# A change to a kernel

A Trainium2 kernel in raw Bass. Each change is traced through the code before it is run; then its result is given, and at the end why.

## The inputs

From the reference program:

~~~python
D_MODEL = 1024
BATCH = 1
SEQ = 512
DEPTH = 1
MIX_WIDTH = D_MODEL
ATTN_WIDTH = D_MODEL // 2
GDN_WIDTH = MIX_WIDTH - ATTN_WIDTH
DIFF_HEAD_DIM = 128
DIFF_QK_DIM = DIFF_HEAD_DIM // 2
DIFF_HEADS = ATTN_WIDTH // DIFF_HEAD_DIM
ATTN_BLOCK = 128
GDN_HEAD_DIM = 128
GDN_HEADS = GDN_WIDTH // GDN_HEAD_DIM
CONV_WIDTH = 4
GDN_CHUNK = 64
IN_COLS = 3 * ATTN_WIDTH + 4 * GDN_WIDTH + 2 * GDN_HEADS
N_KEYS = 128
N_EXPERTS = N_KEYS * N_KEYS
PEER_HEADS = 8
PEER_TOPK = 16
PEER_KEY_DIM = 256
PEER_HALF = PEER_KEY_DIM // 2
PEER_BLOCK = 128
MOD_CHUNKS = 6
NORM_EPS = 1e-6
NEG_INF = -1e30
kernel_name = "hymba_diffattn_gdn_peer_layer"
_drawn_inputs = setup_inputs
def setup_inputs(seed: int = 0) -> dict:
    key = jax.random.key(seed)
    ks = jax.random.split(key, 24)
    D = D_MODEL
    def nrm(k, shape, scale):
        return jax.random.normal(k, shape, jnp.float32) * scale
    dt = jnp.exp(jax.random.uniform(ks[10], (DEPTH, GDN_HEADS), jnp.float32,
                                    minval=math.log(1e-3), maxval=math.log(1e-1)))
    return {
        "x": nrm(ks[0], (BATCH, SEQ, D), 1.0),
        "c": nrm(ks[1], (BATCH, D), 1.0),
        "w_mod": nrm(ks[2], (DEPTH, D, MOD_CHUNKS * D), 0.5 * D ** -0.5),
        "b_mod": nrm(ks[3], (DEPTH, MOD_CHUNKS * D), 0.01),
        "pre_mix_gain": 1.0 + nrm(ks[4], (DEPTH, D), 0.02),
        "post_mix_gain": 1.0 + nrm(ks[5], (DEPTH, D), 0.02),
        "pre_ffn_gain": 1.0 + nrm(ks[6], (DEPTH, D), 0.02),
        "post_ffn_gain": 1.0 + nrm(ks[7], (DEPTH, D), 0.02),
        "w_in": nrm(ks[8], (DEPTH, D, IN_COLS), D ** -0.5),
        "conv_w": nrm(ks[9], (DEPTH, CONV_WIDTH, 3 * GDN_WIDTH), CONV_WIDTH ** -0.5),
        "a_log": jnp.log(jax.random.uniform(ks[11], (DEPTH, GDN_HEADS), jnp.float32,
                                             minval=1.0, maxval=16.0)),
        "dt_bias": dt + jnp.log(-jnp.expm1(-dt)),
        "lambda_q1": nrm(ks[12], (DEPTH, DIFF_QK_DIM), 0.1),
        "lambda_k1": nrm(ks[13], (DEPTH, DIFF_QK_DIM), 0.1),
        "lambda_q2": nrm(ks[14], (DEPTH, DIFF_QK_DIM), 0.1),
        "lambda_k2": nrm(ks[15], (DEPTH, DIFF_QK_DIM), 0.1),
        "attn_norm_gain": 1.0 + nrm(ks[16], (DEPTH, DIFF_HEAD_DIM), 0.02),
        "gdn_norm_gain": 1.0 + nrm(ks[17], (DEPTH, GDN_HEAD_DIM), 0.02),
        "w_out": nrm(ks[18], (DEPTH, MIX_WIDTH, D), MIX_WIDTH ** -0.5),
        "w_query": nrm(ks[19], (DEPTH, D, PEER_HEADS * PEER_KEY_DIM), D ** -0.5),
        "sub_keys": nrm(ks[20], (DEPTH, PEER_HEADS, 2, N_KEYS, PEER_HALF), PEER_HALF ** -0.5),
        "expert_down": nrm(ks[21], (DEPTH, N_EXPERTS, D), D ** -0.5),
        "expert_up": nrm(ks[22], (DEPTH, N_EXPERTS, D), D ** -0.5),
    }
def setup_inputs(seed=0):
    import zlib
    import numpy as np
    out = dict(_drawn_inputs(seed))
    spreads = {}
    factors = {'post_ffn_gain': 8.0, 'lambda_q2': 4.591, 'gdn_norm_gain': 3.018}
    for name, (base, spread) in spreads.items():
        noise = np.random.default_rng([zlib.crc32(name.encode()), seed]).standard_normal(out[name].shape)
        drawn = base * np.exp(spread * noise) if base else spread * noise
        out[name] = __import__('jax').numpy.asarray(drawn.astype(out[name].dtype))
    for name, factor in factors.items():
        out[name] = (out[name] * factor).astype(out[name].dtype)
    return out
~~~

## The kernel

This version passes the check below. Parts that the changes do not touch are left out, as marked.

~~~python
import math
from contextlib import ExitStack
import concourse.bass as bass
from concourse import mybir
F32 = mybir.dt.float32
F32R = mybir.dt.float32r
BF16 = mybir.dt.bfloat16
I32 = mybir.dt.int32
U32 = mybir.dt.uint32
ALU = mybir.AluOpType
ACT = mybir.ActivationFunctionType
AX_X = mybir.AxisListType.X
P = 128
D = 1024
SEQ = 512
KD = D // P
NB = SEQ // P
H = 4
# ... lines 19 to 21 left out
NCH = SEQ // CH
# ... lines 23 to 30 left out
N_TILES = 128
T_VA, T_Z, T_KQ, T_GDN, T_OUT, T_QUERY = 0, 4, 8, 16, 28, 36
SLOT0 = T_KQ + 2
N_MOD = 48
T_DOWN = 52
T_UP = T_DOWN + N_TILES
T_ALL = T_UP + N_TILES
RAW = 4
SPLIT = 2
AHEAD = RAW + 2
WSLOT = 4
BEST = (3, 25, 57, 89)
NG = NB - 1
TD = NG * P
ROWS = 8
PICKS = PH * TOPK
APICK = 8
MGROUP = 16
DOWN_BANK = (6, 7, 4, 5)
GATE_TILE = 116
GATE_BANK = (4, 0)
ASQ_STEPS = (1, 4, 7, 8)
CELLS = N_TILES * P * TD
SGROUP = 8
# ... lines 55 to 61 stand in the diff
FINISH = (3, 0, 1, 2)
def mod_order(m):
    half, r = divmod(m, 24)
    return (3 * half + r % 2, r // 2) if r < 16 else (3 * half + 2, r - 16)
def build(nc, x, c, mod_tiles, mod_bias_col, gain_cols, in_tiles,
          ba_w, conv_col, a_log, dt_bias, lambdas, head_gain_cols, out_tiles, query_tiles, keys_t,
          expert_tiles, out):
    act_dram = nc.dram_tensor("act_scratch", (N_TILES, P, SEQ), F32).ap()
    gate_flat = nc.dram_tensor("gate_scratch", (CELLS + NG * P * PICKS,), F32).ap()
    gate_dram = gate_flat[0:CELLS].rearrange("(n p t) -> n p t", n=N_TILES, p=P)
    x1_dram = nc.dram_tensor("x1_scratch", (NB, P, D), F32).ap()
    with ExitStack() as ctx:
        def sem(name):
            return ctx.enter_context(nc.semaphore(name))
        cursor = [17408]
        def at(name, shape, dt, offset=None):
            size = 2 if dt == BF16 else 4
            for n in shape[1:]:
                size *= n
            offset = cursor[0] if offset is None else offset
            cursor[0] = offset + (size + 31) // 32 * 32
            assert cursor[0] <= 229344, (name, cursor[0])
            return nc.alloc_sbuf_tensor_at(name, shape, dt, offset=offset)
# ... lines 85 to 99 left out
        act_hi = at("act_hi", [P, KD, SEQ], F32R)
        act_lo = at("act_lo", [P, KD, SEQ], F32R)
# ... lines 102 to 105 left out
        modx = at("modx", [P, 4, D], F32, phase)
        l2r = at("l2r", [P, 8, SEQ], F32, phase)
        modr = at("modr", [P, 8, D], F32)
# ... lines 109 to 111 left out
        kq = cursor[0]
        kaT = at("kaT", [P, H, SEQ], F32)
        qaT = at("qaT", [P, H, SEQ], F32)
        osq = at("osq", [P, NB * D], F32, kq)
        va_at = cursor[0]
        va = at("va", [P, NB, 512], F32)
        zs = at("zs", [P, NB, 512], F32)
        k_at = cursor[0] + 4 * SEQ * 4
        qkvT = at("qkvT", [P, 12, SEQ], F32)
        u = at("u", [P, NB, 512], F32, cursor[0] - 4 * SEQ * 4)
        t_base = cursor[0]
        Tm = at("Tm", [P, NB, 512], F32)
        TT = at("TT", [P, NB, 512], F32)
        PM = at("PM", [P, NB, 512], F32)
# ... lines 126 to 133 left out
        vbeta = at("vbeta", [P, NB, 512], F32, after_t)
        c_row = at("c_row", [P, D], F32, after_t + D * 4)
        masks = at("masks", [P, 10, P], F32)
        state = at("state", [P, 512], F32)
        vnew = at("vnew", [P, 512], F32)
        ones = at("ones", [P, P], F32, cursor[0] - 512 * 4)
        mrow = at("mrow", [P, 576], F32, cursor[0] + 3 * P * 4)
        gsm = at("gsm", [P, 288], F32)
        baw = at("baw", [P, KD, 8], F32)
        modcol = at("modcol", [P, 6, KD], F32)
        gcol = at("gcol", [P, 2, KD], F32)
        baT = at("baT", [8, SEQ], F32, kq + 2 * H * SEQ * 4 - SEQ * 4)
        baw_hi = at("baw_hi", [P, KD, 8], F32R, after_t + 2048)
        baw_lo = at("baw_lo", [P, KD, 8], F32R)
        xij = at("xij", [P, 2, P], I32, after_t)
        whi_x = at("whi_x", [P, 2, D // 2], F32R, k_at - 4 * SEQ * 4)
        wlo_x = at("wlo_x", [P, 2, D // 2], F32R)
        whi_y = at("whi_y", [P, 2, D // 2], F32R, k_at + 4 * SEQ * 4)
        wlo_y = at("wlo_y", [P, 2, D // 2], F32R)
        LT = at("LT", [P, NB, 512], F32, acts)
        LM = at("LM", [P, NB, 512], F32)
# ... lines 155 to 160 stand in the diff
        def out_weights(n):
            if n % 4 >= 2:
                return ((whi_x, wlo_x), (whi_y, wlo_y))[n % 4 - 2]
            return (whi[:, n % SPLIT, :].rearrange("p (a n) -> p a n", a=2),
                    wlo[:, n % SPLIT, :].rearrange("p (a n) -> p a n", a=2))
        def o_hi(k):
            return act_hi[:, k, :] if k < 4 else act_lo[:, k - 4, :]
        def o_lo(k):
            return act_hi[:, k + 4, :] if k < 4 else act_lo[:, k, :]
        M_NOT_AFTER, M_NOT_U, M_U, M_FIRST, MT = 0, 1, 2, 3, 4
        def mask4(m):
            return masks[:, m, :].unsqueeze(1).to_broadcast([P, H, P])
        def by_head(ap):
            return ap.rearrange("p (h n) -> p h n", h=H)
        def side(ap, k, odd):
            return ap.rearrange("p (q two b) -> p q two b", two=2, b=2 << k)[:, :, odd, :]
        def odd_T(t):
            return LM[:, t, H * CJ:2 * H * CJ]
# ... lines 179 to 197 left out
        SUMS_AT = 12
        ROW_BANK = (3, 4, 5, 2)
        GRAM_BANK = (6, 0, 3, 4)
        T1_BANK = (5, 2, 3, 4)
        def g16(i):
            return gsm[:, 16 * i:16 * i + 16]
        g_last = gsm[:, 144:160]
        sums = gsm[:, 216:264]
        cum, cum_last, k_sums, q_sums = (gsm[:, 216 + 16 * i:232 + 16 * i] for i in range(4))
        o_ms = gsm[:, 176:208]
        def heads(g0):
            return o_ms.rearrange("p (b g) -> p b g", b=NB)[:, :, g0:g0 + 4]
        alog4 = gsm[:, 208:212]
        dt4 = gsm[:, 212:216]
        bank = [ctx.enter_context(nc.psum_tensor(f"bank{i}", [P, 512], F32)) for i in range(8)]
        cursor[0] = phase
        S = at("S", [P, NB, 2 * PH, P], F32)
        keys = at("keys", [P, 2 * PH, P], F32)
# ... lines 216 to 222 stand in the diff
        late = cursor[0]
        aout = at("aout", [P, 2, SEQ], F32)
        cand = at("cand", [P, PH, 256], F32)
        match = at("match", [P, PH, TOPK, TOPK], BF16)
        topf = at("topf", [P, 2 * PH, TOPK], BF16)
        best = at("best", [P, PH, TOPK], F32)
        pos = at("pos", [P, P], U32)
        posi = at("posi", [P, P], U32)
        posf = at("posf", [P, P], BF16)
        pick = at("pick", [P, 3, P], F32)
        gsum = at("gsum", [P, 2 * PH], F32)
        esp = at("esp", [P, P], F32)
        first_u = at("first_u", [P, P], U32)
        first_f = at("first_f", [P, P], F32)
        cell = at("cell", [P, P], F32)
        spare = at("spare", [P, P], F32)
        idx_cell = at("idx_cell", [P, NG, P], U32)
        merged = at("merged", [P, NG, P], F32)
# ... lines 241 to 244 left out
        a_in = at("a_in", [P, RAW, TD], F32)
        g_in = at("g_in", [P, RAW, TD], F32)
        coef = at("coef", [P, WSLOT, TD], F32)
        chi = at("chi", [P, WSLOT, TD], F32R)
        clo = at("clo", [P, WSLOT, TD], F32R)
# ... lines 250 to 262 left out
        s_hi = sem("split_hi_ready")
        s_lo = sem("split_lo_ready")
# ... lines 265 to 274 left out
        s_modu = sem("mod_used")
# ... lines 276 to 300 left out
        s_baT = sem("ba_columns")
# ... lines 302 to 310 left out
        s_sc = sem("attn_scores")
# ... lines 312 to 335 left out
        s_uw = sem("gdn_uw")
# ... lines 337 to 369 left out
        s_zm = sem("zeros_made")
        s_zst = sem("gate_cells_zeroed")
# ... lines 372 to 374 left out
        s_gin, GIN0 = s_modl[4:8], 16 * 6
        s_cf = sem("coef_ready")
        s_chi = sem("coef_hi")
        s_clo = sem("coef_lo")
        s_x1l = sem("x1_landed")
        s_idx = sem("sparse_picks_ready")
        s_asp = [sem(f"picked_acts_landed{i}") for i in range(2)]
        s_csp = sem("picked_coefs_ready")
        s_rowl = [sem(f"picked_row_pair_landed{i}") for i in range(ROWS // 2)]
        s_axpy = sem("picked_row_added")
        s_yb = sem("y_block_done")
        s_yq = sem("y_squares")
        s_yqa = sem("y_first_half_squares")
        s_ym = sem("y_mean_square")
        s_ysq = sem("y_half_squared")
        s_yr = sem("y_root")
        s_yo = [sem(f"out_ready{b}") for b in range(NB)]
        s_out = sem("out_stored")
# ... lines 393 to 400 stand in the diff
        def raw_wait(eng, n):
            eng.wait_ge(s_raw[n % RAW], 16 * (n // RAW + 1))
        block = ctx.enter_context(nc.Block())
        @block.sync
        def _(sp):
            dq = sp.dma_start
            dq(c_row[0:1, :], c.unsqueeze(0)).then_inc(s_crow, 16)
            for b in range(NB):
                dq(xn[:, b, :], x[b]).then_inc(s_x[b], 16)
            for dst, src in [(gaincol[:], gain_cols), (modbcol[:], mod_bias_col), (baw[:], ba_w)]:
                dq(dst, src).then_inc(s_c, 16)
# ... lines 412 to 419 stand in the diff
                if n >= RAW:
                    sp.wait_ge(s_lo, n - RAW + 1)
                dq(raw[:, n % RAW, :], src).then_inc(s_raw[n % RAW], 16)
            for m in range(16):
                load_mod(m)
                if m % 4 == 3:
                    for n in (m // 2 - 1, m // 2):
                        load_raw(n, in_tiles[4 * (n % 2) + n // 2])
            for dst, src in [(mrow[:, 0:48], conv_col),
                             (hgain, head_gain_cols),
                             (alog4, a_log.partition_broadcast(P)),
# ... lines 431 to 451 stand in the diff
                sp.wait_ge(s_x1[b], 1)
                dq(x1_dram[b], xn[:, b, :]).then_inc(s_x1o, 16)
            sp.wait_ge(s_hlo, 2 * KD)
            sp.wait_ge(s_x1o, 16 * NB)
            dq(keys[:], keys_t).then_inc(s_key, 16)
            for n in range(4, 16):
                load_raw(T_QUERY + n, query_tiles[n])
            for n in range(AHEAD):
                load_raw(T_DOWN + n, expert_tiles[n])
            def down_tiles(t0, count):
                with sp.Fori(0, count // 4) as i:
                    for j in range(4):
                        t = i * 4 + (t0 + j)
                        sp.wait_ge(s_act, t + 1)
                        dq(act_dram[t], aout[:, j % 2, :]).then_inc(s_ast[j % 2], 16)
                        sp.wait_ge(s_lo, t + (T_DOWN + AHEAD - RAW + 1))
                        slot = (T_DOWN + AHEAD + j) % RAW
                        dq(raw[:, slot, :], expert_tiles[t + AHEAD]).then_inc(s_raw[slot], 16)
            def gates_in(t, j):
                dq(a_in[:, j, :], act_dram[t, :, 0:TD]).then_inc(s_ain[j], 16)
                dq(g_in[:, j, :], gate_dram[t]).then_inc(s_gin[j], 16)
            down_tiles(0, 8)
            for m in range(40, N_MOD):
                load_mod(m)
            down_tiles(8, N_TILES - 12)
            sp.wait_ge(s_idx, 1)
            for r in range(2):
                sp.wait_ge(s_sct[r], 8 * PICKS * NG)
            for r in range(2):
                sp.wait_ge(s_ast[r], 16 * 4)
# ... lines 482 to 484 left out
            for r in range(2):
                sp.wait_ge(s_ast[r], 16 * (N_TILES // 2))
            def up_tile(t, j, raw_more, gates_more):
                slot = (T_UP + AHEAD + j) % RAW
                if raw_more:
                    sp.wait_ge(s_lo, t + (T_UP + AHEAD - RAW + 1))
                    dq(raw[:, slot, :], expert_tiles[t + (N_TILES + AHEAD)]).then_inc(s_raw[slot], 16)
                if gates_more:
                    sp.wait_ge(s_cf, t + RAW)
                    gates_in(t + 2 * RAW - 1, (j + RAW - 1) % RAW)
            for r in range(RAW - 1):
                sp.wait_ge(s_cf, r + 1)
                gates_in(r + RAW, r)
            with sp.Fori(0, N_TILES // 4 - 2) as i:
                for j in range(4):
                    up_tile(i * 4 + j, j, True, True)
            for b in range(NB):
                dq(x1[:, b, :], x1_dram[b]).then_inc(s_x1l, 16)
            for t in range(N_TILES - 8, N_TILES):
                up_tile(t, t % 4, t + AHEAD < N_TILES, t + 2 * RAW - 1 < N_TILES)
            for b in FINISH:
                for half in range(2):
                    if b == FINISH[-1] or half == 0:
                        sp.wait_ge(s_yo[b], half + 1)
                    if b == FINISH[-1]:
                        w = slice(half * 512, (half + 1) * 512)
                        dq(out[b][:, w], yo[:, b, w]).then_inc(s_out, 16)
                    elif half == 0:
                        dq(out[b], yo[:, b, :]).then_inc(s_out, 16)
            sp.wait_ge(s_out, 16 * (NB + 1))
        @block.gpsimd
        def _(pool):
# ... lines 517 to 526 left out
            g.iota(iotaN[:], pattern=[[1, P]], base=0, channel_multiplier=0,
                   allow_small_or_imprecise_dtypes=True)
            g.iota(tokcol, pattern=[[P, NB]], base=0, channel_multiplier=1,
                   allow_small_or_imprecise_dtypes=True)
            g.drain()
            g.affine_select(out=ident[:], in_=ident[:], compare_op=ALU.not_equal, fill=1.0, base=0,
                            pattern=[[-1, P]], channel_multiplier=1).then_inc(s_pool, 1)
            def lo(n, j):
                pool.wait_ge(s_hi, n + 1)
                g.tensor_tensor(wlo[:, j % SPLIT, :], raw[:, j % RAW, :],
                                whi[:, j % SPLIT, :].bitcast(F32), ALU.subtract).then_inc(s_lo, 1)
            def lows(t0, t1):
                with pool.Fori(0, (t1 - t0) // RAW) as i:
                    for j in range(RAW):
                        lo(i * RAW + (t0 + j), t0 + j)
            def by_head(ap):
                return ap.rearrange("p (h n) -> p h n", h=H)
            pool.wait_ge(s_lo, T_KQ)
            lo(T_KQ, T_KQ)
# ... lines 546 to 554 stand in the diff
                g.tensor_copy(odd_T(t).rearrange("p (q b) -> p q b", b=4 << k),
                              side(Tm[:, t, :], k + 1, 1)).then_inc(s_od, 1)
                if n in QG_STEPS:
                    b = QG_STEPS.index(n)
                    pool.wait_ge(s_kg, 2 * NB)
                    pool.wait_ge(s_ce, NB)
                    q = qkvT[:, 0:H, b * P:(b + 1) * P]
                    last = g.tensor_tensor(q, q, by_head(egT[:, b, :]), ALU.mult)
            last.then_inc(s_qg, 1)
            for n in range(T_OUT, T_OUT + 2):
                lo(n, n)
            pool.wait_ge(s_uw, NB)
            for c in range(NCH - 1):
                pool.wait_ge(s_st, c + 1)
                g.tensor_tensor(by_head(carried), by_head(state[:]),
                                g_last[:, 4 * c:4 * c + 4].unsqueeze(2).to_broadcast([P, H, P]),
                                ALU.mult).then_inc(s_car, 1)
            for n in range(T_OUT + 2, T_QUERY):
                pool.wait_ge(s_hi, n + 1)
# ... lines 574 to 579 stand in the diff
                                whi4[:, 2 + n, :].bitcast(F32), ALU.subtract).then_inc(s_lo, 1)
            for n in range(T_QUERY + 2, T_QUERY + 4):
                lo(n, n)
            lows(T_QUERY + 4, T_DOWN)
            for n in range(T_DOWN, T_DOWN + POOL_DOWN):
                pool.wait_ge(s_hi, n + 1)
                g.tensor_tensor(wlo4[:, n % WSLOT, :], raw[:, n % RAW, :],
                                whi4[:, n % WSLOT, :].bitcast(F32), ALU.subtract).then_inc(s_lo, 1)
# ... lines 588 to 594 stand in the diff
                        pool.wait_ge(s_mrg, (b * PICKS + k) // MGROUP + 1)
                    q = (b * PICKS + k) // SGROUP
                    if k % SGROUP == 0 and q >= 2:
                        pool.wait_ge(s_sct[q % 2], 16 * SGROUP * (q // 2))
                    paced = [FIRST_PACED + m * (LAST_PACED - FIRST_PACED) // (NG * PICKS)
                             for m in (b * PICKS + k - 1, b * PICKS + k)]
                    if paced[1] > paced[0] or (b, k) == (0, 0):
                        pool.wait_ge(s_act, paced[1])
                    g.indirect_dma_start(
                        out=gate_cells,
                        out_offset=bass.IndirectOffsetOnAxis(ap=idx_cell[:, b, k:k + 1], axis=0),
                        in_=merged[:, b, k:k + 1], in_offset=None).then_inc(s_sct[q % 2], 16)
            def gather_acts(q):
                if q >= 2:
                    pool.wait_ge(s_csp, q - 1)
                for k in range(q * APICK, (q + 1) * APICK):
                    g.indirect_dma_start(
                        out=asp[:, k:k + 1], out_offset=None, in_=act_cells,
                        in_offset=bass.IndirectOffsetOnAxis(ap=idx_act[:, k:k + 1], axis=0)
# ... lines 614 to 631 left out
        def _(act):
            sc = nc.scalar
            def hi(n):
# ... lines 635 to 641 left out
                elif n >= SPLIT:
# ... lines 643 to 715 left out
            for b in range(NB):
                sc.copy(va[:, b, :], bank[b][:]).then_inc(s_nat, 1)
# ... lines 718 to 753 left out
            for s in range(T_OUT - SLOT0):
                if s < H * NB:
                    hi(SLOT0 + s + 2)
                if SLOT0 + s < T_GDN:
                    kq_copy(SLOT0 + s)
                if s == H * NB:
                    act.wait_ge(s_oa, SUMS_AT + 1)
                    sc.activation(k_sums, k_sums, ACT.Ln, bias=eps_t).then_inc(s_l2r, 1)
                    act.wait_ge(s_l2, 1)
                    sc.activation(q_sums, bank[2][:, 0:16], ACT.Ln, bias=eps_t).then_inc(s_l2r, 1)
                if s < H * NB:
                    exps(s)
                if 1 <= s <= H * NB:
                    copy_t(s - 1)
                if s == H * NB:
                    act.wait_ge(s_used, T_OUT - 1)
                    sc.copy(v_copy[10][:], bank[T_OUT % 2][:]).then_inc(s_vc, 1)
                    hi(T_OUT)
                if s in (10, 14):
                    g = (s - 10) // 4
                    c0 = GDN_ORDER[4 * g]
                    act.wait_ge(s_conv, 4 * g + 4)
# ... lines 776 to 782 stand in the diff
                    act.wait_ge(s_silu, g + 1)
                    for n in range(c0, c0 + 4):
                        sc.activation(l2r[:, n, :], qkvT[:, n, :], ACT.Square).then_inc(s_sq, 1)
            act.wait_ge(s_gcol2, 1)
            sc.activation(g16(G_BEXP), g16(G_B), ACT.Exp)
            sc.activation(g16(G_DEC), g16(G_DEC), ACT.Exp)
            sc.activation(g_last, cum_last, ACT.Exp)
            for t in range(NB):
                act.wait_ge(s_du[0], t + 1)
                sc.activation(E[:, t, :], E[:, t, :], ACT.Exp).then_inc(s_de, 1)
            act.wait_ge(s_used, T_OUT)
            sc.copy(v_copy[11][:], bank[(T_OUT - 1) % 2][:]).then_inc(s_vc, 1)
            def first_t(t):
                act.wait_ge(s_t1, t + 1)
                sc.copy(Tm[:, t, :], bank[T1_BANK[t]][:]).then_inc(s_td, 1)
            def last_tap(m):
                act.wait_ge(s_vc, m - 9)
                c = GDN_ORDER[m]
                sc.mul(qkvT[:, c, :], v_copy[m][:], conv_w[:, c, 3:4]).then_inc(s_vtap, 1)
# ... lines 802 to 819 left out
            for n in range(6 * NB):
# ... lines 821 to 824 left out
                if n < NB:
                    sc.copy(PM[:, t, :], bank[t % 2][:]).then_inc(s_pc, 1)
                elif n < 5 * NB:
                    sc.copy(PM[0:CJ, t, 0:H * CJ], bank[t % 2][0:CJ, 0:H * CJ]).then_inc(s_pc, 1)
                else:
                    sc.copy(PM[CJ:P, t, 0:H * CJ], bank[t % 2][CJ:P, 0:H * CJ]).then_inc(s_pc, 1)
# ... lines 831 to 837 left out
                if n == VK_STEPS[0]:
                    hi(T_OUT + 1)
                if n in V_STEPS:
                    silu_v(V_STEPS.index(n))
                if n in ASQ_STEPS:
                    b = ASQ_STEPS.index(n)
                    act.wait_ge(s_oa, H * NB)
                    last = head_squares(b, 0, vbeta)
# ... lines 846 to 855 left out
            for t in range(NB):
                act.wait_ge(s_uw, t + 1)
# ... lines 858 to 886 left out
            def out_hi(n):
                raw_wait(act, n)
                if n >= T_OUT + 4:
# ... lines 890 to 892 left out
            out_hi(T_OUT + 2)
            out_hi(T_OUT + 3)
            for k in range(4, KD):
                o_rounded(k)
                if k % 2 == 0:
                    out_hi(T_OUT + 2 + k // 2)
# ... lines 899 to 902 left out
            out_hi(T_OUT + 6)
            out_hi(T_OUT + 7)
# ... lines 905 to 1004 left out
            for n, b in enumerate(FINISH):
                for half in range(2):
                    if b < NG:
                        act.wait_ge(s_yb, NB - 1 + 2 * b + half + 1)
                    elif half == 0:
# ... lines 1010 to 1017 left out
        def _(pe):
            mm = nc.tensor.matmul
            def split_wait(n):
                pe.wait_ge(s_lo, n + 1)
# ... lines 1022 to 1088 left out
            last.then_inc(s_baT, 1)
            for n in range(T_KQ, SLOT0):
# ... lines 1091 to 1097 left out
            def scores(i):
# ... lines 1099 to 1111 left out
                last.then_inc(s_sc, 1)
# ... lines 1113 to 1120 left out
            def values(i):
# ... lines 1122 to 1132 left out
                for j in range(b + 1):
                    last = mm(bank[7][:, 0:HD], pT[:, i % 2, j * P:(j + 1) * P],
                              va[:, j, h * HD:(h + 1) * HD], start=(j == 0), stop=(j == b))
# ... lines 1136 to 1171 left out
            for s in range(T_OUT - SLOT0):
                n = SLOT0 + s
# ... lines 1174 to 1178 left out
                if n == T_OUT - 1:
# ... lines 1180 to 1187 left out
                elif s == H * NB:
# ... lines 1189 to 1202 left out
            def c_rows(t):
# ... lines 1204 to 1206 left out
                elif t >= 2:
# ... lines 1208 to 1230 left out
            def level_p(n):
# ... lines 1232 to 1241 left out
                for h in range(H):
                    if k == 0:
                        last = mm(bank[t % 2][:, hs(h)], LM[:, t, hs(h)], Tm[:, t, hs(h)],
                                  start=True, stop=True)
                    else:
                        last = mm(bank[t % 2][0:CJ, cj(h)], LM[:, t, cj(h)],
                                  side(Tm[:, t, hs(h)], k, 0), start=True, stop=True)
                last.then_inc(s_pp, 1)
            def level_t(n):
# ... lines 1251 to 1258 left out
                for h in range(H):
                    if k == 0:
                        last = mm(bank[2 + t % 2][:, hs(h)], TT[:, t, hs(h)], PM[:, t, hs(h)],
                                  start=True, stop=True)
                    else:
                        last = mm(bank[2 + t % 2][:, cj(h)], TT[0:CJ, t, hs(h)], PM[0:CJ, t, cj(h)],
                                  start=True, stop=True)
                last.then_inc(s_tt, 1)
            def t_transposes(n):
# ... lines 1268 to 1276 left out
                for h in range(H):
                    if n < 4 * NB:
                        last = nc.tensor.transpose(bank[4 + t % 2][0:CJ, hs(h)], odd_T(t)[:, cj(h)], ident[:])
                    else:
                        last = nc.tensor.transpose(bank[4 + t % 2][:, hs(h)], Tm[:, t, hs(h)], ident[:])
                last.then_inc(s_tr, 1)
            def join_p(t):
# ... lines 1284 to 1286 left out
                for h in range(H):
                    last = mm(bank[t % 2][CJ:P, h * CJ:(h + 1) * CJ], LT[:, t, h * HD + CJ:(h + 1) * HD],
                              Tm[:, t, h * HD:h * HD + CJ], start=True, stop=True)
                last.then_inc(s_pp, 1)
            def join_t(t):
# ... lines 1292 to 1297 left out
                for h in range(H):
                    last = mm(bank[2 + t % 2][0:CJ, h * CJ:(h + 1) * CJ], PM[CJ:P, t, h * CJ:(h + 1) * CJ],
                              TT[CJ:P, t, h * HD + CJ:(h + 1) * HD], start=True, stop=True)
                last.then_inc(s_tt, 1)
            for n in range(6 * NB + 1):
                if n < 5 * NB:
                    level_p(n)
                elif n < 6 * NB:
# ... lines 1306 to 1308 left out
                elif n > 5 * NB:
# ... lines 1310 to 1321 left out
            for t in range(NB):
# ... lines 1323 to 1328 left out
                for h in range(H):
                    mm(bank[2 * (t % 2)][:, hs(h)], TT[:, t, hs(h)], vbeta[:, t, hs(h)], start=True, stop=True)
# ... lines 1331 to 1333 left out
                last.then_inc(s_uw, 1)
# ... lines 1335 to 1379 left out
            def out_tile(n):
                split_wait(n)
                pe.wait_ge(s_olo, 2 * (n - T_OUT) + 2)
                h, l = out_weights(n)
                for b in range(NB):
                    if n == T_OUT and b == 2:
                        pe.wait_ge(s_oc, NCH)
                    for kk in range(2):
                        k = 2 * (n - T_OUT) + kk
# ... lines 1389 to 1392 left out
            for n in range(T_OUT, T_OUT + 2):
                out_tile(n)
                for k in range(2 * (n - T_OUT) + 4, 2 * (n - T_OUT) + 6):
                    head_transposes(k)
            for n in range(T_OUT + 2, T_OUT + 4):
                out_tile(n)
            for b in range(NB):
                for q in range(4):
                    n = T_OUT + 4 + q
# ... lines 1402 to 1460 left out
            def down_tile(i, j, free):
                t = i * 4 + j
                pe.wait_ge(s_lo, t + (T_DOWN + 1))
# ... lines 1464 to 1489 left out
            def up_tile(t, j, start):
                pe.wait_ge(s_lo, t + (T_UP + 1))
# ... lines 1492 to 1505 left out
            for b in range(NG):
                for half in range(2):
                    for t in range(N_TILES - LAST, N_TILES):
                        if b == 0 and half == 0:
                            pe.wait_ge(s_lo, t + (T_UP + 1))
# ... lines 1511 to 1514 left out
        def _(dve):
# ... lines 1516 to 1540 left out
            def mod_tile(m):
                if m == 0:
                    dve.wait_ge(s_cc, 1)
                part, k = mod_order(m)
                t, landed, count = mod_slot(m)
                dve.wait_ge(landed, count)
                v.tensor_tensor_reduce(out=t, in0=t, in1=gate_f[:], scale=1.0, scalar=0.0, op0=ALU.mult,
                                       op1=ALU.add, accum_out=modcol[:, part, k:k + 1]).then_inc(s_modu, 1)
            def mod_columns(half, k0, k1):
                v.drain()
                w = slice(k0, k1)
                tt(bcol[:, half, w], modcol[:, 3 * half, w], modbcol[:, 3 * half, w], ALU.add)
                tt(acol[:, half, w], modcol[:, 3 * half + 1, w], modbcol[:, 3 * half + 1, w], ALU.add)
                v.drain()
                stt(out=acol[:, half, w], in0=acol[:, half, w], scalar=1.0, in1=gaincol[:, half, w],
                    op0=ALU.add, op1=ALU.mult).then_inc(s_cols, 1)
# ... lines 1557 to 1565 left out
            def weight_low(n):
                dve.wait_ge(s_hi, n + 1)
                tt(wlo[:, n % SPLIT, :], raw[:, n % RAW, :], whi[:, n % SPLIT, :].bitcast(F32),
                   ALU.subtract).then_inc(s_lo, 1)
# ... lines 1570 to 1577 left out
            mod_tile(0)
            mod_tile(1)
            mod_columns(0, 0, 1)
            mod_tile(2)
            low(0, 0, wk)
            mod_tile(3)
            mod_columns(0, 1, 2)
            weight_low(0)
            low(0, 1, wk)
            mod_tile(4)
            weight_low(1)
            for q in range(1, 4):
                for m in range(4 * q, 4 * q + 4):
                    if m >= 5:
                        mod_tile(m)
                    if q >= 2 and m == 4 * q + 1:
                        weight_low(2 * q - 1)
                mod_columns(0, 2 * q, 2 * q + 2)
                weight_low(2 * q)
                low(0, 2 * q, wk)
                low(0, 2 * q + 1, wk)
            weight_low(T_KQ - 1)
            dve.wait_ge(s_bas, 1)
            tt(baw_lo[:], baw[:], baw_hi[:].bitcast(F32), ALU.subtract).then_inc(s_bas, 1)
            for m in range(16, 24):
                mod_tile(m)
            gate_columns(0)
            def conv_part(n, ps, j):
                c = GDN_ORDER[n]
                o = qkvT[:, c, :]
                if j == 3:
                    return ts(o, ps, conv_w[:, c, 3:4], None, ALU.mult)
                s = 3 - j
                v.drain()
                return stt(out=o[:, s:], in0=ps[:, 0:SEQ - s], scalar=conv_w[:, c, j:j + 1],
                           in1=o[:, s:], op0=ALU.mult, op1=ALU.add)
            def conv(n):
                dve.wait_ge(s_used, T_GDN + n + 1)
                for j in (3, 2, 1, 0):
                    last = conv_part(n, bank[n % 2][:], j)
                last.then_inc(s_conv, 1)
            dve.wait_ge(s_hc, 16 * 5)
            l64 = lam_in.rearrange("p (a n) -> p a n", a=4)
            for m in range(2):
                tt(l64[:, m, :], l64[:, m, :], l64[:, 2 + m, :], ALU.mult)
            v.drain()
            v.tensor_reduce(lam[:, 0:2], l64[:, 0:2, :], AX_X, ALU.add).then_inc(s_lam, 1)
            ts(hgain[:, 0:1], hgain[:, 0:1], 1.0 - LAMBDA_INIT, None, ALU.mult)
# ... lines 1626 to 1635 stand in the diff
            ts(lam[:, 2:3], lam[:, 2:3], LAMBDA_INIT, -1.0, ALU.add, ALU.mult)
            dve.wait_ge(s_ba, 1)
            ba = bank[3][:, 0:32].rearrange("p (t c) -> p t c", t=NB)
            def th(ap):
                return ap.rearrange("p (t h) -> p t h", t=NB)
            v.tensor_copy(th(g16(G_BETA)), ba[:, :, 0:4])
            tt(th(g16(G_Y)), ba[:, :, 4:8], dt4.unsqueeze(1).to_broadcast([P, NB, H]), ALU.add)
            v.drain()
            stt(out=g16(G_AY), in0=g16(G_Y), scalar=-1.0, in1=g16(G_Y), op0=ALU.mult,
                op1=ALU.max).then_inc(s_lam, 1)
            dve.wait_ge(s_lame, 2)
            ts(g16(G_BETA), g16(G_BETA), 1.0, None, ALU.add)
            ts(g16(G_LNB), g16(G_LNB), -1.0, LOG_FLOOR, ALU.mult, ALU.max)
            stt(out=g16(G_SP), in0=g16(G_Y), scalar=0.0, in1=g16(G_SP), op0=ALU.max, op1=ALU.add)
            v.drain()
            v.reciprocal(g16(G_BETA), g16(G_BETA))
            stt(out=th(g16(G_LOG)), in0=th(g16(G_SP)), scalar=-1.0,
                in1=alog4.unsqueeze(1).to_broadcast([P, NB, H]), op0=ALU.mult, op1=ALU.mult)
            def biased(i):
# ... lines 1655 to 1660 left out
                dve.wait_ge(s_sc, i + 1)
# ... lines 1662 to 1693 left out
                tt(g16(G_DEC), cum_last, g16(G_A), ALU.subtract).then_inc(s_gcol2, 1)
            def q_column():
                dve.wait_ge(s_l2r, 2)
                stt(out=g16(G_C), in0=q_sums, scalar=-0.5, in1=cum, op0=ALU.mult, op1=ALU.add)
                v.drain()
                ts(g16(G_C), g16(G_C), math.log(HD ** -0.5), None, ALU.add).then_inc(s_gcol2, 1)
            def decay_args(out, t, row_bank, mask):
                for h in range(H):
                    w = slice(h * HD, (h + 1) * HD)
                    last = stt(out=out[:, t, w], in0=bank[row_bank][:, w],
                               scalar=g16(G_A)[:, 4 * t + h:4 * t + h + 1], in1=masks[:, mask, :],
                               op0=ALU.subtract, op1=ALU.add)
                return last
            v.drain()
            for s in range(T_OUT - SLOT0):
                if 3 <= s <= H * NB + 1:
                    attn_out(s - 3)
                if s < H * NB:
# ... lines 1712 to 1725 stand in the diff
            attn_out(H * NB - 1)
            q_column()
            def level_factors(t):
                dve.wait_ge(s_kg, t + 1)
                dve.wait_ge(s_de, t + 1)
                tt(LT[:, t, :], E[:, t, :], bank[GRAM_BANK[t]][:], ALU.mult)
            def first_level(t):
                tt(by_head(TT[:, t, :]), by_head(LT[:, t, :]), mask4(M_FIRST), ALU.mult)
            def first_inverse(t):
                tt(by_head(TT[:, t, :]), ident[:].unsqueeze(1).to_broadcast([P, H, P]),
                   by_head(TT[:, t, :]), ALU.subtract).then_inc(s_t0, 1)
            def c_args(t):
                dve.wait_ge(s_row, NB + t + 1)
                decay_args(QKT, t, 7 - t % 2, M_NOT_U).then_inc(s_du[1], 1)
            def decayed_qk(t):
                dve.wait_ge(s_ce, t + 1)
                dve.wait_ge(s_kg, NB + t + 1)
                tt(QKT[:, t, :], QKT[:, t, :], bank[7 - t % 2][:], ALU.mult).then_inc(s_vtd, 1)
# ... lines 1744 to 1764 left out
            dve.wait_ge(s_used, T_OUT)
# ... lines 1766 to 1779 left out
            def scaled_vk(t):
                dve.wait_ge(s_vt, t + 1)
                tt(by_head(vbeta[:, t, :]), by_head(bank[6][:]), bc(g16(G_BETA), t), ALU.mult)
# ... lines 1783 to 1785 left out
            def updated(n):
                k, t = divmod(n, NB)
                dve.wait_ge(s_tt, n + 1)
                if k == 0:
                    tt(Tm[:, t, :], Tm[:, t, :], bank[2 + t % 2][:], ALU.subtract).then_inc(s_tm, 1)
                else:
                    even = side(Tm[:, t, :], k, 0)
# ... lines 1793 to 1848 left out
            def o_remainder(k):
                dve.wait_ge(s_ohi, k + 1)
                stt(out=o_lo(k), in0=bank[6 + k % 2][:], scalar=hgain[:, k // 4:k // 4 + 1],
                    in1=o_hi(k).bitcast(F32), op0=ALU.mult, op1=ALU.subtract).then_inc(s_olo, 1)
            dve.wait_ge(s_uwc, NB)
            for c in range(NCH):
                dve.wait_ge(s_wS, c + 1)
                tt(vnew[:], u[:, c, :], bank[0][:], ALU.subtract).then_inc(s_vn, 1)
                if c == 0:
                    o_remainder(0)
                if c >= 1:
                    mean_squares(c - 1)
                if c < NCH - 1:
                    dve.wait_ge(s_car, c + 1)
                    dve.wait_ge(s_kv, c + 1)
                    tt(state[:], carried, bank[1][:], ALU.add).then_inc(s_st, 1)
                if c < NCH - 1:
                    o_remainder(c + 1)
                if c >= 1:
                    gated_heads(c - 1)
                if c >= 2:
                    normed_heads(c - 2)
            normed_heads(NB - 2)
# ... lines 1872 to 1879 stand in the diff
                v.drain()
                ts(rstd[:, b:b + 1], rstd[:, b:b + 1], 1.0 / D, EPS, ALU.mult, ALU.add).then_inc(s_ym, 1)
            def block_root(b):
                dve.wait_ge(s_yr, b + 1)
                v.reciprocal(rstd[:, b:b + 1], rstd[:, b:b + 1])
                v.drain()
            def y_by_gate(b, half):
                w = slice(half * 512, (half + 1) * 512)
                tt(xs2[:, b, w], bank[4 * half + b][:], gate_m[:, w], ALU.mult)
            def x1_mean(b):
                dve.wait_ge(s_ssq, 3 + b)
                ts(rx[:, b:b + 1], ssq[:, b:b + 1], 1.0 / D, EPS, ALU.mult, ALU.add).then_inc(s_msq, 1)
            def x1_root(b):
                dve.wait_ge(s_rt, 2 + b)
                v.reciprocal(rx[:, b:b + 1], rx[:, b:b + 1]).then_inc(s_rx, 1)
            for b in range(NB):
                dve.wait_ge(s_yqa, b + 1)
                y_by_gate(b, 0)
# ... lines 1898 to 1921 left out
            def splits(count):
                for _ in range(count):
                    n = split[0]
                    if n == T_DOWN + POOL_DOWN:
                        dve.wait_ge(s_lo, n)
                    dve.wait_ge(s_hi, n + 1)
                    tt(wlo4[:, n % WSLOT, :], raw[:, n % RAW, :], whi4[:, n % WSLOT, :].bitcast(F32),
                       ALU.subtract).then_inc(s_lo, 1)
# ... lines 1930 to 1963 left out
            def sparse_picks():
                ts(idx_row[:], esp[:], float(N_TILES * P), None, ALU.add)
                ts(idx_act[:], esp[:], float(SEQ), tokcol[:, NG:NB], ALU.mult, ALU.add)
                v.tensor_copy(gsp[:], pick[:, 2, :]).then_inc(s_idx, 1)
            def merge(b):
# ... lines 1969 to 1972 left out
                ts(cell[:], esp[:], float(TD), tokcol[:, b:b + 1], ALU.mult, ALU.add)
# ... lines 1974 to 1976 left out
                stt(out=spare[:], in0=spare[:], scalar=float(CELLS + b * P * (PICKS - 1)), in1=cell[:],
# ... lines 1978 to 2024 left out
            def retrieve(b):
# ... lines 2026 to 2066 left out
                else:
                    for m in range(40, N_MOD):
                        mod_tile(m)
# ... lines 2070 to 2145 left out
def kernel(**inputs):
# ... lines 2147 to 2160 left out
    A = 512
    qa, ka, va = w_in[:, 0:A], w_in[:, A:2 * A], w_in[:, 2 * A:3 * A]
# ... lines 2163 to 2166 left out
    arrays = {
# ... lines 2168 to 2173 left out
        "in_tiles": np.concatenate([natural_tiles(va), natural_tiles(z),
# ... lines 2175 to 2182 left out
        "out_tiles": natural_tiles(a["w_out"][0]),
# ... lines 2184 to 2196 left out
    return r.results[0]["out"].reshape(1, SEQ, D)
~~~

## The check

Each version is built for the chip and then run in the instruction-level simulator with its race detector on. The run must end, and the outputs must be finite and agree with the reference within bounds. A version can fail by a data race, a semaphore race, a deadlock, NaN or inf, wrong values, a read of memory that it has not written, or a refusal by the build. The simulator fills memory that was never written with NaN and refuses most reads of bytes that still belong to an earlier tile. The race detector takes semaphore waits and drains, with what follows from them, as order. Queue order serves between TensorE's matmuls and transposes, except in the row-tile case below; on another engine it does not order a compute instruction's write after an earlier compute instruction's read, whatever the distance. It also counts as data races, when nothing orders them, two engines on one PSUM bank and 32-partition quadrant, reads included; two matmuls from different row tiles of one tiling mode into one bank and quadrant; and two Pool instructions in which different Q7 cores both read or both write the same 16 partitions, the cores being counted from each operand's start partition. A wait on an engine's compute instruction covers its earlier compute instructions. Most reads of SBUF or PSUM bytes last written under another tensor's name are refused, padding included.

## Change 1, to the kernel above

~~~diff
--- before.py
+++ after.py
@@ -55,7 +55,10 @@
 FIRST_PACED, LAST_PACED = 7, 124
 POOL_DOWN = 9
 LAST = 2
-EARLY = 32
+EARLY = 28
+FILLS = 24
+FILL_FROM = 13
+LATE_SLOTS = 6
 GDN_ORDER = (4, 5, 6, 7, 0, 1, 2, 3, 8, 9, 10, 11)
 WARM = 11
 WARM_QUERY = 6
@@ -155,6 +158,9 @@
         QKT = at("QKT", [P, NB, 512], F32)
         wT = at("wT", [P, NB, 512], F32)
         egT = at("egT", [P, NB, 512], F32, cursor[0] - NB * 512 * 4)
+        zeros = vbeta
+        late_mods = [ap[:, a:a + 2, :].rearrange("p a n -> p (a n)")
+                     for ap in (Tm, PM, va) for a in (0, 2)]
         carried = vbeta[:, 0, :]
         E = vbeta
         v_copy = {10: state, 11: vnew}
@@ -216,7 +222,6 @@
         qTs = at("qTs", [P, 2, SEQ], F32)
         hfl2 = at("hfl2", [P, 4, SEQ], F32)
         modf = at("modf", [P, 8, D], F32, phase + 32 * 1024)
-        zeros = at("zeros", [P, NB * SEQ], F32, kq)
         cursor[0] = phase + 64 * 1024
         whi4 = at("whi4", [P, WSLOT, D], F32R)
         wlo4 = at("wlo4", [P, WSLOT, D], F32R)
@@ -393,8 +398,10 @@
         def mod_slot(m):
             if m < 16:
                 t = modr[:, m % 8, :]
+            elif m < EARLY:
+                t = modx[:, m % 4, :] if m % 8 < 4 else modr[:, m % 4, :]
             elif m < 40:
-                t = modx[:, m % 4, :] if m % 8 < 4 else modr[:, m % 4, :]
+                t = late_mods[(m - EARLY) % LATE_SLOTS]
             else:
                 t = modf[:, m % 8, :]
             return t, s_modl[m % 8], 16 * (m // 8 + 1)
@@ -412,8 +419,10 @@
             def load_mod(m):
                 if m == 16:
                     sp.wait_ge(s_xT, KD)
-                if 8 <= m < 40:
+                if 8 <= m < EARLY:
                     sp.wait_ge(s_modu, m - 7)
+                elif EARLY + LATE_SLOTS <= m < 40:
+                    sp.wait_ge(s_modu, m - LATE_SLOTS + 1)
                 dst, landed, _ = mod_slot(m)
                 dq(dst, mod_tiles[m]).then_inc(landed, 16)
             def load_raw(n, src):
@@ -431,21 +440,30 @@
                              (dt4, dt_bias.partition_broadcast(P)),
                              (lam_in, lambdas.partition_broadcast(P))]:
                 dq(dst, src).then_inc(s_hc, 16)
+            gate_cells = gate_flat[0:CELLS].rearrange("(p q) -> p q", p=P)
             for n in range(T_KQ, T_OUT):
-                for m in range(4 * n - 16, min(4 * n - 12, 40)):
+                for m in range(4 * n - 16, min(4 * n - 12, EARLY)):
                     load_mod(m)
                 load_raw(n, in_tiles[n if n < T_GDN else T_GDN + GDN_ORDER[n - T_GDN]])
+                if n == FILL_FROM:
+                    sp.wait_ge(s_zm, 1)
+                for q in range(max(2 * (n - FILL_FROM), 0), min(2 * (n - FILL_FROM) + 2, FILLS)):
+                    dq(gate_cells[:, q * NB * SEQ:(q + 1) * NB * SEQ],
+                       zeros[:].rearrange("p t n -> p (t n)")).then_inc(s_zst, 16)
             for n in range(4):
                 load_raw(T_OUT + n, out_tiles[n])
-            gate_cells = gate_flat[0:CELLS].rearrange("(p q) -> p q", p=P)
-            sp.wait_ge(s_zm, 1)
-            for q in range(TD * P // (NB * SEQ)):
-                dq(gate_cells[:, q * NB * SEQ:(q + 1) * NB * SEQ], zeros[:]).then_inc(s_zst, 16)
-            for n in range(4, 8):
-                load_raw(T_OUT + n, out_tiles[n])
+            load_raw(T_OUT + 4, out_tiles[4])
+            load_raw(T_OUT + 5, out_tiles[5])
+            sp.wait_ge(s_uw, NB)
+            for m in range(EARLY, EARLY + LATE_SLOTS):
+                load_mod(m)
+            load_raw(T_OUT + 6, out_tiles[6])
+            load_raw(T_OUT + 7, out_tiles[7])
             sp.wait_ge(s_on, NB)
             for b in range(NB):
                 dq(xn[:, b, :], x[b]).then_inc(s_xr, 16)
+            for m in range(EARLY + LATE_SLOTS, 40):
+                load_mod(m)
             for n in range(4):
                 load_raw(T_QUERY + n, query_tiles[n])
             for b in range(NB):
@@ -546,9 +564,9 @@
             lo(T_KQ + 1, T_KQ + 1)
             pool.wait_ge(s_lo, SLOT0 + 1)
             lo(SLOT0 + 1, SLOT0 + 1)
+            pool.wait_ge(s_baT, 1)
+            g.memset(zeros[:], 0.0).then_inc(s_zm, 1)
             lows(SLOT0 + 2, T_OUT)
-            pool.wait_ge(s_sc, H * NB)
-            g.memset(zeros[:], 0.0).then_inc(s_zm, 1)
             for n in range(4 * NB):
                 k, t = divmod(n, NB)
                 pool.wait_ge(s_tm, n + 1)
@@ -574,6 +592,7 @@
                 h, l = out_weights(n)
                 g.tensor_tensor(l[:], raw[:, n % RAW, :].rearrange("p (a n) -> p a n", a=2),
                                 h[:].bitcast(F32), ALU.subtract).then_inc(s_lo, 1)
+            pool.wait_ge(s_modu, EARLY + LATE_SLOTS + 2)
             for n in range(2):
                 pool.wait_ge(s_hi, T_QUERY + n + 1)
                 g.tensor_tensor(wlo4[:, 2 + n, :], raw[:, (T_QUERY + n) % RAW, :],
@@ -588,7 +607,7 @@
             act_cells = act_dram.rearrange("n p s -> (n p s)").unsqueeze(1)
             expert_rows = expert_tiles.rearrange("n p d -> (n p) d")
             gate_cells = gate_flat.unsqueeze(1)
-            pool.wait_ge(s_zst, 16 * TD * P // (NB * SEQ))
+            pool.wait_ge(s_zst, 16 * FILLS)
             for b in range(NG):
                 for k in range(PICKS):
                     if k % MGROUP == 0:
@@ -776,7 +795,7 @@
                     sc.activation(qkvT[:, c0:c0 + 4, :], qkvT[:, c0:c0 + 4, :],
                                   ACT.Silu).then_inc(s_silu, 1)
                     if g == 0:
-                        act.wait_ge(s_modu, 40)
+                        act.wait_ge(s_modu, EARLY)
                 if s in (11, 14):
                     g = (s - 11) // 3
                     c0 = GDN_ORDER[4 * g]
@@ -1626,10 +1645,9 @@
             dve.wait_ge(s_baT, 1)
             v.tensor_copy(baT[:], bank[2][0:8, :]).then_inc(s_bac, 1)
             for m in range(24, EARLY):
-                if m == 29:
-                    dve.wait_ge(s_lo, SLOT0)
-                    weight_low(SLOT0)
                 mod_tile(m)
+            dve.wait_ge(s_lo, SLOT0)
+            weight_low(SLOT0)
             dve.wait_ge(s_lame, 1)
             tt(lam[:, 2:3], lam[:, 0:1], lam[:, 1:2], ALU.subtract)
             v.drain()
@@ -1712,14 +1730,11 @@
                     biased(s)
                 if s == H * NB:
                     k_columns()
-                for m in range(EARLY + 2 * s, min(EARLY + 2 * s + 2, 40)):
-                    mod_tile(m)
-                if EARLY + 2 * s == 38:
-                    mod_columns(1, 0, KD)
                 if T_GDN <= SLOT0 + s < T_OUT - 2:
                     conv(SLOT0 + s - T_GDN)
                 if s < H * NB:
                     difference(s)
+            dve.wait_ge(s_zst, 16 * FILLS)
             for t in range(NB):
                 dve.wait_ge(s_row, t + 1)
                 decay_args(E, t, ROW_BANK[t], M_NOT_AFTER).then_inc(s_du[0], 1)
@@ -1872,8 +1887,16 @@
             mean_squares(NB - 1)
             gated_heads(NB - 1)
             normed_heads(NB - 1)
-            for k in range(4, KD):
-                o_remainder(k)
+            mod_tile(28)
+            o_remainder(4)
+            o_remainder(5)
+            for m in range(29, 32):
+                mod_tile(m)
+            o_remainder(6)
+            o_remainder(7)
+            for m in range(32, 40):
+                mod_tile(m)
+            mod_columns(1, 0, KD)
             def block_mean(b):
                 dve.wait_ge(s_yq, b + 1)
                 tt(rstd[:, b:b + 1], ssq2[:, 2 * b:2 * b + 1], ssq2[:, 2 * b + 1:2 * b + 2], ALU.add)
~~~

### Trace

1. The diff by hunk.
 - Constants: `EARLY` 32→28; new `FILLS` 24, `FILL_FROM` 13, `LATE_SLOTS` 6.
 - `zeros` becomes a name for `vbeta`; `late_mods` is six [P, 1024] views of Tm, PM and va; the old `zeros` at kq is removed.
 - `mod_slot`: m 28..39 go to `late_mods`.
 - `load_mod`: m 8..27 wait as before, 28..33 have no own wait, 34..39 wait `s_modu >= m-5`.
 - SP: zero fills move into the T_KQ..T_OUT loop; mods 28..33 follow `s_uw`, mods 34..39 follow the x reload.
 - Pool: memset moves up behind `s_baT`; new `s_modu >= 36` before the query lows; the `s_zst` count is written `16 * FILLS`.
 - ACT: `s_modu` 40→28.
 - DVE: tiles 24..27, then `weight_low(SLOT0)`; mod tiles leave the attention loop; new `s_zst` wait; tiles 28..39 and `mod_columns(1, 0, KD)` go around `o_remainder(4..7)`.

2. Fill count and shapes. CELLS = 128·128·384 = 6291456, so each of 128 rows has 49152 cells; 49152/2048 = 24. At n=8 the range is (0, -8), empty; n=13 gives q 0,1; n=18 gives 10,11; n=24 gives 22,23; n=25 gives (24,24), empty. That makes 24 fills and `s_zst` = 384, which both waiters ask for. vbeta flattened is [P, 2048] F32, equal to the target slice. No intermediate count is waited on, so shared increments of 16 are harmless.

3. Can SP hang on `s_zm` at n=13? Pool's memset needs `s_baT` and its own `lo(11)`. `pool.wait_ge(s_lo, SLOT0 + 1)` needs 11, which DVE's `weight_low(10)` brings after mod tiles 24..27. Those loads are issued at n=10 (range 24..28), before raw 10. Raw 11 and raw 13 are issued before the `s_zm` wait. DVE's `wait_ge(s_lo, SLOT0)` needs Pool's lows of 8 and 9, which precede the `s_baT` wait. `s_baT` is raised by PE before its T_KQ loop. No cycle appears.

4. Does the memset overwrite something live? vbeta covers after_t to after_t+8 KiB, holding xij, baw_hi, baw_lo and c_row. PE's ba matmuls finish with `last.then_inc(s_baT, 1)`, which the memset awaits. DVE's read of baw_hi precedes the tile-10 low, also awaited. gate_f's address is left out, but tiles 40..47 still read it in the down phase with no reload printed, after E and vbeta have been rewritten, so its bytes cannot lie there in a working program. Attention scratch is in left-out lines; nothing printed places any in vbeta.

5. First writer after the fills: E is vbeta, written by `decay_args(E, ...)`. `dve.wait_ge(s_zst, 16 * FILLS)` stands immediately before. Full counts mean that every source has been read and every byte landed. ACT's Exp on E waits `s_du[0]`, behind this. Names agree, since both are vbeta. Closed.

6. Are Tm, PM and va free at `s_uw >= 4`? PE's u/w matmuls take TT, made from Tm by transposes; DVE's last Tm update precedes those transposes. Pool's side copies and ACT's PM copies feed earlier PE levels and joins. va is read by `values`, earlier on PE, and written by ACT before that. One wait on PE's fourth `s_uw` covers these. Each view is two rows of 512, contiguous, 1024 = D; the DMA writes and the DVE reads use the same tensor name.

7. Slot reuse. m=28,29 take Tm; 30,31 PM; 32,33 va; 34 returns to slot 0 and waits `s_modu >= 29`, meaning that tile 28 is done. m=36 waits 31 (tile 30 done), m=39 waits 34 (tile 33 done). The in-place output of `tensor_tensor_reduce` is covered by the same increment.

8. Could two loads share a landed semaphore in flight? Load 28 shares s_modl[4] with 20, consumed before the DVE work behind `s_uw`. Load 34 follows 26; load 36 follows 28 and waits 31; load 39 follows 31 and waits 34. Loads 40..47 follow 32..39; they stand behind the down tiles, whose activations need the second modulation columns. The total stays six loads per semaphore, so GIN0 = 96 holds.

9. Late deadlock. SP: mods 28..33, then raw 34 (needs `s_lo` 31) and raw 35 (32), then `s_on`. Pool produces lows 30 and 31 after the carried loop without needing `s_modu`. DVE reaches tile 28 after `normed_heads`; `o_remainder(4)` needs ACT, whose out tiles 30..33 are loaded with low counts up to 30. SP's load 35 needs 30, so DVE's tile 29, after `o_remainder(5)`, which needs no query tile. Tiles 32 and 33 are already loaded. Pool's wait for 36 comes after all out-tile lows and needs loads 34 and 35 only, issued before any query raw. All progress.

10. Why 36, when 38 and 39 are still unread? With whi4 at phase+64 KiB, wlo4 slots 2,3 lie at phase+88..96 KiB. Counting modx/l2r 16, then modr 32, kq would be phase+48 and Tm phase+104, which misses wlo4. Lines 109 to 111 may move the cursor; with kq at phase+32 Tm would be exactly +88..96, and tiles 34,35 its last tenants, matching 36. Under the first reading va would be at +64..72, whi4 slots 0,1, first written at T_DOWN, after the FFN input and hence after tile 39. Either layout is ordered.

11. hfl2 at phase+44..52 and aout and cand from phase+96 may cover va or PM, but they are written from modulated FFN data or later. modf is loaded behind `s_act`. ACT's scratch for squaring y is left out; if it lay in PM or va it could race, yet no printed line puts it there.

12. l2r shares modx. modx now ends with tile 27, and ACT waits `s_modu` 28 before Square writes. Correct. `mod_columns(1, 0, KD)` drains before reading the accumulators, and its `s_cols` increment is still one.

13. Weighing: no certain fault is found. The riskiest new access is the DMA of late mod tiles into Tm, PM and va, closed by `sp.wait_ge(s_uw, NB)` and `s_modu >= m-5`, with Pool's wait for 36 against wlo4. What remains is hidden scratch. The forecast is a pass.

Verdict before the run: it passes the check (chance of passing: 80 in 100).

### Result

The version passed the check. It also gave the right result on a Trainium2 chip.

## Why change 1 passed

A near version failed with a data race:

~~~text
RaceCondition: Single-core race (core 0)
WRITE(wlo4_119) without proper synchronization with prior op WRITE(Tm_79) which is DVE instruction #483, but this WRITE is only synchronized with DVE instructions through #482.
Prior Instruction I-8288 : DVE TENSOR_TENSOR_REDUCE wait:S[mod_then_act_landed2]>=80 out=[dt.float32@Tm_79_set:[[2048, 128], [1, 1024]], dt.float32@modcol_98_set+29:[[48, 128], [1, 1]]] in=[dt.float32@Tm_79_set:[[2048, 128], [1, 1024]], dt.float32@gate_f_58_set:[[1024, 128], [1, 1024]], 0, 1] isa_opcode=174 verify=True op_name=TENSOR_TENSOR_REDUCE rd1_en=True subdim=0 shape=CustomDveShape.TTSS imm2=0.0 row=1 perf_max=0 stateful=False 
[cut]
~~~

From that version to this one:

~~~diff
--- before.py
+++ after.py
@@ -593,4 +593,5 @@
                 g.tensor_tensor(l[:], raw[:, n % RAW, :].rearrange("p (a n) -> p a n", a=2),
                                 h[:].bitcast(F32), ALU.subtract).then_inc(s_lo, 1)
+            pool.wait_ge(s_modu, EARLY + LATE_SLOTS + 2)
             for n in range(2):
                 pool.wait_ge(s_hi, T_QUERY + n + 1)
~~~

It most easily breaks where a late modulation tile shares bytes with the split weights. `late_mods` puts tiles 28, 29, 34 and 35 in Tm, and Pool then writes `wlo4[:, 2 + n, :]`. The line that keeps this right is `pool.wait_ge(s_modu, EARLY + LATE_SLOTS + 2)`. It waits for 36, so tiles 0 to 35 are done, and 34 and 35 are Tm's last tenants.

The near version lacks only that line. Its message names DVE #483, a write of Tm waiting `landed2]>=80`. By `16 * (m // 8 + 1)` and `m % 8`, this is tile 34, and modcol+29 agrees: part 3, column 5.

"Through #482" also fits. The query raw loads stand behind SP's load of tile 39, which waits `s_modu` for 39 - 6 + 1 = 34, covering tiles up to 33. Raw load, ACT split and Pool low carry that order and nothing newer.

The deciding rule comes from the check: only semaphore waits, drains and what follows from them order two engines. The message shows the byte overlap. The last tiles, 36 to 39, lie in PM and va, outside what this wait must cover. Reuse among the late tiles is held by the wait for m - 5, and the first use of Tm, PM and va by `sp.wait_ge(s_uw, NB)`.

The trace in hindsight. Step 10 decided it: it asked why the wait is for 36 and tied it to tiles 34 and 35 in Tm against wlo4 slots 2 and 3. It left two layouts open. The message settles that Tm's first two rows overlap wlo4, so the one that "misses wlo4" is not the real one. The offset "exactly +88..96" fits but is not printed.

The counts in steps 2, 3, 7, 8 and 9 recount correctly, among them 24 fills, 384, 31 for tile 36, 34 for tile 39, and 96 for GIN0. Steps 4, 10 and 11 rested on left-out lines: the place of gate_f, the cursor, and ACT's scratch. The passing run found no conflict there.

To carry over. When loads are moved later into borrowed buffers, find each buffer's last tenant and check that the next owner of those bytes, on whatever engine, waits for that tenant's reader; an order inherited through the load queue may stop one tile short.
